# A change to a kernel

A Trainium2 kernel in raw Bass. Each change is traced through the code before it is run; then its result is given, and at the end why.

## The inputs

From the reference program:

~~~python
D_MODEL = 1024
BATCH = 1
SEQ = 256
DEPTH = 2
N_MIXERS = 2
N_RG_LAYERS = (DEPTH + 1) // 2
N_NSA_LAYERS = DEPTH // 2
RMS_EPS = 1e-6
D_FF = 4 * D_MODEL
D_RNN = D_MODEL
RG_BLOCKS = 4
RG_BLOCK_W = D_RNN // RG_BLOCKS
CONV_W = 4
RG_C = 8.0
N_HEADS = 16
HEAD_DIM = D_MODEL // N_HEADS
N_KV_GROUPS = 4
HEADS_PER_GROUP = N_HEADS // N_KV_GROUPS
CMP_LEN = 32
CMP_STRIDE = 16
CMP_RATIO = CMP_LEN // CMP_STRIDE
SLC_LEN = 64
N_SELECT = 16
WINDOW = 512
Q_BLOCK = 128
Q_COLS = N_HEADS * HEAD_DIM
KV_COLS = N_KV_GROUPS * HEAD_DIM
GATE_COLS = 3 * N_HEADS
NSA_IN_COLS = Q_COLS + 6 * KV_COLS + GATE_COLS
ALIBI_MAX = 8.0
NEG_INF = -1e30
FORCE_BONUS = 1e4
CHUNK = 64
N_A = DEPTH // 2
N_B = DEPTH - N_A
ALPHA = (2.0 * DEPTH) ** 0.25
BETA = (8.0 * DEPTH) ** -0.25
A_HEAD_DIM = 64
A_HEADS = D_MODEL // A_HEAD_DIM
LORA_W = 64
LORA_A = 64
LORA_G = 128
GN_EPS = 64e-5
B_HEAD_DIM = 64
B_HEADS = D_MODEL // (2 * B_HEAD_DIM)
SUBLN_EPS = 1e-5
REL_BUCKETS = 32
REL_MAX_DIST = 128
def setup_inputs(seed=0):
    out = dict(first_inputs(seed))
    for name, value in second_inputs(seed + 1).items():
        if name != "x":
            out[name + "_2"] = value
    return out
def setup_inputs(seed=0):
    import zlib
    import numpy as np
    out = dict(_drawn_inputs(seed))
    spreads = {}
    factors = {'norm_mix': 4.052,
     'norm_final': 2.861,
     'rg_b_a': 8.0,
     'rg_b_x': 8.0,
     'nsa_b_gate': 51.377,
     'nsa_pe_k': 60.474,
     'nsa_pe_v': 39.862,
     'a_w1_2': 5.345,
     'a_w2_2': 5.247,
     'a_a0_2': 6.697,
     'a_lnx_g_2': 16.612,
     'a_lnx_b_2': 44.118,
     'b_lam_2': 3.976,
     'b_subln_g_2': 5.523,
     'norm_ffn': 3.864}
    for name, (base, spread) in spreads.items():
        noise = np.random.default_rng([zlib.crc32(name.encode()), seed]).standard_normal(out[name].shape)
        drawn = base * np.exp(spread * noise) if base else spread * noise
        out[name] = __import__('jax').numpy.asarray(drawn.astype(out[name].dtype))
    for name, factor in factors.items():
        out[name] = (out[name] * factor).astype(out[name].dtype)
    return out
~~~

## The kernel

This version passes the check below. Parts that the changes do not touch are left out, as marked.

~~~python
import math
from contextlib import ExitStack
import concourse.bass as bass
import numpy as np
from concourse import mybir
P = 128
D = 1024
T = 256
NC = D // P
FF = 4 * D
TILE = 4096
RING = 3
# ... lines 13 to 21 left out
CMP_LEN, CMP_STRIDE = 32, 16
NCMP = T // CMP_STRIDE - 1
CH = 64
NT = T // CH
# ... lines 26 to 28 left out
FBLOCKS = FF // 512
NORMS = 9
def _mlp_tiles(layer):
    return [f"{kind}{layer}_{b}" for b in range(FBLOCKS) for kind in ("up", "down")]
TILE_ORDER = (
    ["rg_x0", "rg_x1", "rg_gates", "rg_y0", "rg_y1", "rg_o0", "rg_o1"] + _mlp_tiles(0)
    + ["nsa_v", "nsa_c", "nsa_q0", "nsa_w1", "nsa_q1", "nsa_k", "nsa_o0", "nsa_o1"] + _mlp_tiles(1)
    + ["rw_k0", "rw_k1", "rw_lora", "rw_r0", "rw_r1", "rw_v0", "rw_v1", "rw_o0", "rw_o1"] + _mlp_tiles(2)
# ... lines 37 to 43 stand in the diff
    if QUARTERS.get(_name, 4):
        SPLIT_AT[_name] = _n
        HIGH_SLOT[_name] = len(_order) % 2
        PAIR_BEFORE[_name] = _order[-2] if len(_order) > 1 else None
        _n += QUARTERS.get(_name, 4)
        _order.append(_name)
PARAM_COLS = [("conv_w", 32), ("conv_b", 8), ("b_a", 8), ("b_x", 8), ("lam", 8),
              ("b_gate", 1), ("pe", 2 * CMP_LEN), ("w2", 2 * DH),
# ... lines 52 to 67 left out
TURN, BANK, USE = {}, [], []
def _turns(name, n, first=None):
    TURN[name] = len(BANK)
# ... lines 71 to 109 left out
    TURN[_n] = len(BANK)
# ... lines 111 to 122 left out
for _n, _w in [("w_k", 4), ("w_h", 1), ("a_h", 1), ("g_h", 1), ("wa_z", 8), ("kk", 1), ("g_z", 4),
# ... lines 124 to 129 left out
for _t in range(NT):
# ... lines 131 to 134 left out
    if _t < NT - 1:
        _turns(("wkv_s", _t), 1, 3)
    _turns(("wkv_y", _t), 1, 4 + _t)
_turns(("wkv_turned", NT - 1), 1, 2)
# ... lines 139 to 154 left out
TURN_OF = {"rg_x0": ("rg_x0", 1), "rg_x1": ("rg_x1", 1), "rg_gates": (("rg_gates", 1), 3), "rg_y0": (("rg_y", 1), 0),
           "rg_y1": (("rg_y", 3), 0), "rg_o0": (("acc", 1, (1, 0)), 0), "rg_o1": (("acc", 1, (1, 1)), 0),
           "nsa_c": ("c_in", 1), "nsa_q0": (("q", 1), 0), "nsa_q1": (("q", 3), 0), "nsa_w1": ("c_hid", 0), "nsa_k": (("k", 1), 0),
           "nsa_v": ("v", 1), "nsa_o0": (("acc", 3, (1, 0)), 0), "nsa_o1": (("acc", 3, (1, 1)), 0),
           "rw_k0": ("w_k", 1), "rw_k1": ("w_k", 3), "rw_lora": ("g_z", 3), "rw_r0": (("w_r", 0), 1), "rw_r1": (("w_r", 1), 1),
           "rw_v0": ("w_v", 1), "rw_v1": ("w_v", 3), "rw_o0": (("acc", 5, (1, 0)), 0), "rw_o1": (("acc", 5, (1, 1)), 0),
           "da_q0": (("da_q", 1), 0), "da_q1": (("da_q", 3), 0), "da_k0": (("da_k", 1), 0), "da_k1": (("da_k", 3), 0),
           "da_v0": ("da_v", 1), "da_v1": ("da_v", 3), "da_o0": (("acc", 7, (1, 0)), 0), "da_o1": (("acc", 7, (1, 1)), 0)}
def build(nc, weights, params, consts, rows, heads, t5, x_in, out):
# ... lines 164 to 170 left out
    with ctx:
# ... lines 172 to 176 left out
        work = sb("work", [P, 17, NC * T])
# ... lines 178 to 184 left out
        def over(name, i, shape):
            return nc.alloc_sbuf_tensor_at(name, shape, f32r, offset=work_at + 4 * NC * T * i)
        psum = ctx.enter_context(nc.psum_tensor("psum", [P, 8, 512], f32))
        tv_dram = nc.dram_tensor("t5_bias", [8, 384], f32, kind="Internal").ap()
        low = nc.alloc_sbuf_tensor_at("w_low", [P, RING, TILE], f32r, offset=ring_at)
        high = over("w_high", 0, [P, 2, TILE])
        act_split = over("act_split", 4, [P, NC, 2, T])
        act_raw = work[:, 4:6, :].rearrange("p a f -> p (a f)").rearrange("p (c s t) -> p c s t", c=NC, s=2)
        JUNK, XN = 14, 15
        spread, head_cols = con[:, 0:T], con[:, T:T + 64]
        scales = work[:, 16, :].rearrange("p (r d) -> p r d", r=2)
        up_split = over("up_split", 6, [P, 4, 2, T])
# ... lines 197 to 202 left out
        xc_split = over("xc_split", 9, [P, NC, 2, T])
# ... lines 204 to 215 left out
        gate_split = over("gate_split", 14, [P, 2, NC * 48])
# ... lines 217 to 223 left out
        SM_NLAM, SM_GSUB, SM_LAM, SM_BGATE, SM_SP = 560, 562, 564, 566, 568
        SM_HALF_A, SM_HALF_X = 624, 632
        RW_MIX_K, RW_MIX_W, RW_MIX_A, RW_MIX_G = 4, 5, 6, 7
        RW_X8, RW_XX, RW_K, RW_KK, RW_SIG, RW_B, RW_G, RW_R, RW_TMP = 8, 9, 10, 11, 12, 13, 14, 15, 16
        RW_V, RW_VT, RW_P, RW_LC = 6, 7, 8, 9
        RW_X, RW_BT, RW_T1, RW_KT, RW_LM, RW_Y = 11, 12, 10, 16, 15, 13
        y_parts = [over("y_split_a", 10, [P, 4, 2, T]), over("y_split_b", 15, [P, 4, 2, T])]
        y_raws = [work[:, i, :].rearrange("p (c s t) -> p c s t", c=4, s=2) for i in (10, 15)]
# ... lines 232 to 237 stand in the diff
        rw_y = units(RW_Y)
        rw_ar = work[:, 4:6, :].rearrange("p a f -> p (a f)").rearrange("p (c n a t) -> p c n a t", c=NC, n=NT, a=2)
        rw_gk = work[:, 2:4, :].rearrange("p a f -> p (a f)").rearrange("p (c n t) -> p c n t", c=NC, n=NT)
        rw_gb = work[:, 8:10, :].rearrange("p a f -> p (a f)").rearrange("p (c n t) -> p c n t", c=NC, n=NT)
        rw_s = work[:, RW_X, 0:512].rearrange("p (c i) -> p c i", c=NC)
        rw_g = work[:, RW_X, 512:1024].rearrange("p (c i) -> p c i", c=NC)
        rw_u = work[:, RW_X, 1024:1536].rearrange("p (c i) -> p c i", c=NC)
        head_rstd = small[:, 0:T]
        lora_h = small[:, 0:512].rearrange("p (a t) -> p a t", a=2)
        rw_pc = small[:, 512:544].rearrange("p (c n) -> p c n", c=NC)
        DA_Q, DA_K, DA_V, DA_O, DA_SQ = 6, 7, 8, 14, 15
        da_v = work[:, DA_V, :].rearrange("p (k f) -> p k f", k=2)
        da_bias = work[:, 9, :].rearrange("p (h k) -> p h k", h=8)
# ... lines 251 to 256 left out
        def sig(name):
            if name not in sems:
                sems[name] = ctx.enter_context(nc.semaphore(name))
            return sems[name]
        ln_eps, gn_eps = nst[:, 18:19], nst[:, 38:39]
        slot_full = [sig(f"slot_full{i}") for i in range(RING)]
        bank_filled = sig("bank_filled")
# ... lines 264 to 270 left out
        def cst(name, parts=slice(0, P)):
# ... lines 272 to 275 left out
        def chunks(i):
            return work[:, i, :].rearrange("p (c t) -> p c t", c=NC)
# ... lines 278 to 281 left out
        def bank2(q, a=2):
            return psum[:, BANK[q], :].rearrange("p (a t) -> p a t", a=a)
        def half(i):
            return slice(64 * i, 64 * i + 64)
# ... lines 286 to 289 left out
        def tile_done(eng, name):
# ... lines 291 to 299 left out
            elif name == "rw_lora":
# ... lines 301 to 307 left out
            def done(self, ins, name):
                self.n[name] = self.n.get(name, 0) + 1
                self.last = name
                ins.then_inc(sig(name), 1)
# ... lines 312 to 319 left out
        def _(sp):
# ... lines 321 to 327 left out
            for quarter in range(4):
                f = slice(1024 * quarter, 1024 * quarter + 1024)
# ... lines 330 to 345 left out
        def _(pe):
            mm = nc.tensor.matmul
            def open_bank(q):
                if USE[q]:
                    pe.wait_ge(bank_taken[BANK[q]], USE[q])
            def idle(q, n):
                for _ in range(n):
                    mm(bank(q), view(zeros[:, 0:1], [[0, P]]), view(zeros[:, 0:1], [[0, 512]]), start=True, stop=True)
            def whole_tile(name):
                n = TILE_AT[name]
                pe.wait_ge(slot_full[n % RING], 16 * (n // RING + (1 if n % RING else 0)))
                return ring[:, n % RING, :]
            def split_tile(name):
                return high[:, HIGH_SLOT[name], :], low[:, TILE_AT[name] % RING, :]
# ... lines 360 to 369 left out
            def norm(i, th, warm=0, halves=(0, 1)):
                for n in halves:
                    q = TR[i][(th, n)]
                    open_bank(q)
                    if n == 0:
                        idle(q, warm)
                    pe.wait_ge(sig("normed"), 4 * i + 2 * th + n + 1)
                    for c in range(4):
                        at = 512 * n + P * c
                        src = x[:, th, at:at + P] if i >= 4 else buf(XN)[:, th * D + at:th * D + at + P]
                        last = nc.tensor.transpose(bank(q)[:, P * c:P * c + P], src, cst("ident"))
                    last.then_inc(bank_filled, 1)
            def project(name, q, src, ready=None, warm=0, beside=None, ms=range(4), second=None):
                turns = [q, second or q + 1]
                w_hi, w_lo = split_tile(name)
                for m in ms:
                    if m % 2 == 0:
                        open_bank(turns[m // 2])
                        if m == 0:
                            idle(q, warm)
                    for k in range(NC):
                        if m == 0 and k % 2 == 0:
                            quarter_in(name, k // 2)
                        if m == 0 and ready:
                            ready(k)
                        at = k * 512 + m * P
                        last = product(bank2(turns[m // 2])[:, m % 2, :], w_hi[:, at:at + P], w_lo[:, at:at + P],
                                       src[:, k, 0, :], src[:, k, 1, :], k == 0, k == NC - 1)
                        if beside:
                            beside(8 * m + k)
                    if m % 2:
                        last.then_inc(bank_filled, 1)
            def project_pairs(name, turns, ms=range(4)):
                w_hi, w_lo = split_tile(name)
                for m in ms[::2]:
                    q = turns[m // 2]
                    open_bank(q)
                    for k in range(NC):
                        if m == 0 and k % 2 == 0:
                            quarter_in(name, k // 2)
                        for sub in range(2):
                            at = k * 512 + (m + sub) * P
                            for w, a in ((w_hi, 0), (w_hi, 1), (w_lo, 0)):
                                last = mm(bank2(q)[:, sub, :], w[:, at:at + P], act_split[:, k, a, :],
# ... lines 414 to 433 stand in the diff
                    t = slice(P * th, P * th + P)
                    open_bank(q)
                    for k in ks:
                        if th == 0 and k % 2 == 0:
                            quarter_in(name, k // 2)
                        if ready:
                            ready(th, k)
                        f = slice(k * 512, k * 512 + 512)
                        mm(bank(q), src[:, k, 0, t], w_hi[:, f], start=(k == 0), stop=False)
                        mm(bank(q), src[:, k, 0, t], w_lo[:, f], start=False, stop=False)
                        last = mm(bank(q), src[:, k, 1, t], w_hi[:, f], start=False, stop=(k == NC - 1))
# ... lines 445 to 447 left out
            def first_tile(name, turns, i, beside):
                w_hi, w_lo = split_tile(name)
                for th, q in enumerate(turns):
                    t = slice(P * th, P * th + P)
                    open_bank(q)
                    for step in range(3 * NC):
                        k = step % NC
                        f = slice(k * 512, k * 512 + 512)
# ... lines 456 to 471 left out
            def project_out(name, i, src, ready=None, halves=(0, 1), ks=range(NC)):
# ... lines 473 to 475 left out
                for n in halves:
                    project_tokens(f"{name}{n}", [ACC[i][(th, n)] for th in range(2)], src,
                                   ready if n == 0 else None, front if n else None, ks)
# ... lines 479 to 503 left out
            def first_half(ready):
                def once(th, k):
                    if th == 0:
                        ready(k)
                return once
            def mlp(layer, warm):
# ... lines 510 to 525 left out
                idle(first, warm)
                first_tile(f"up{layer}_0", [first, first + 2], i, first_beside)
                for b in range(FBLOCKS):
# ... lines 529 to 559 left out
                    def down(m, th, n, pairs, start, stop):
                        for i, (a, w) in enumerate(pairs):
                            f = slice(m * D + n * 512, m * D + n * 512 + 512)
# ... lines 563 to 600 left out
            def project_high_first(name, q, ready):
                w_hi, w_lo = split_tile(name)
                def term(m, k, w, a, start=False, stop=False):
                    at = k * 512 + m * P
                    return mm(bank2(q + m // 2)[:, m % 2, :], w[:, at:at + P], act_split[:, k, a, :],
# ... lines 606 to 608 left out
                for k in range(NC):
                    if k % 2 == 0:
                        pe.wait_ge(weights_high, SPLIT_AT[name] + k // 2 + 1)
                    ready(k)
# ... lines 613 to 628 left out
            idle(TR[0][(0, 0)], 28)
# ... lines 630 to 632 left out
            idle(TURN["rg_x0"], 2)
# ... lines 634 to 673 left out
            w_cmp = whole_tile("nsa_w1")
# ... lines 675 to 694 left out
            project("nsa_q0", TURN[("q", 0)], act_split, beside=beside_first_queries, second=TURN[("q", 1)])
# ... lines 696 to 712 left out
            project("nsa_q1", TURN[("q", 2)], act_split, beside=beside_more_queries, ms=(0, 1))
            compressed_heads()
            project("nsa_q1", TURN[("q", 3)] - 1, act_split, ms=(2, 3))
# ... lines 716 to 718 left out
            for k in range(NC):
                f = slice(k * 48, k * 48 + 48)
# ... lines 721 to 724 left out
            def beside_keys(step):
# ... lines 726 to 740 left out
                if step == 8:
# ... lines 742 to 744 left out
                    for th in range(2):
                        last = nc.tensor.transpose(bank(q)[:, th * 48:th * 48 + 48], gate_rows[:, th * P:th * P + P],
                                                   cst("ident", slice(0, 48))[:, 0:48])
# ... lines 748 to 763 left out
            project("nsa_k", TURN[("k", 0)], act_split, beside=beside_keys, second=TURN[("k", 1)])
# ... lines 765 to 825 left out
            def lora_up(q, w, at, n, out_rows, src, ready):
                pe.wait_ge(sig("mixed"), 4 * ready - 4)
                open_bank(q)
                for k in range(NC):
                    last = mm(psum[out_rows, BANK[q], 0:T], w[:, at + k * n:at + k * n + n], src[:, k, :],
                              start=(k == 0), stop=(k == NC - 1))
                last.then_inc(bank_filled, 1)
            def lora_down(q0, w, at, rows, hid, hid_turn):
                read_out(pe, hid_turn)
                for m in range(NC):
# ... lines 836 to 838 left out
                    last = mm(bank2(q)[:, m % 2, :], w[rows, at + m * P:at + m * P + P], hid,
# ... lines 840 to 842 left out
            def head_sums(q0, src, ready=None, counts=None):
                for i in range(4):
                    q = q0 + i
                    if ready:
                        pe.wait_ge(sig(ready), counts[i])
                    open_bank(q)
                    mm(bank(q), cst("mean_head"), src[:, i * 512:i * 512 + 512],
                       start=True, stop=True).then_inc(bank_filled, 1)
            def head_rows(q, src):
                open_bank(q)
                for sub in range(2):
                    for g in range(4):
                        last = mm(psum[32 * g:32 * g + 32, BANK[q], 0:T], head_cols[:, 32 * sub:32 * sub + 32],
                                  src[:, 2 * g + sub, :], start=(sub == 0), stop=(sub == 1))
                last.then_inc(bank_filled, 1)
            def head_spread(q0):
                for g in range(4):
                    open_bank(q0 + g)
                for sub in range(2):
                    for g in range(4):
                        r = slice(32 * g, 32 * g + 32)
                        last = mm(bank2(q0 + g)[:, sub, :], spread[r, P * sub:P * sub + P], head_rstd[r, :],
# ... lines 865 to 867 left out
            def per_unit(q, c0, fn, width):
                open_bank(q)
                for c in range(c0, c0 + 512 // (NT * width)):
                    for tc in range(NT):
                        for hf in range(2):
                            at = ((c - c0) * NT + tc) * width
# ... lines 874 to 876 left out
            q = TURN["w_k"]
            w = whole_tile("rw_k0")
            open_bank(q)
            open_bank(q + 1)
            idle(q, 7)
            for th in range(2):
                t = slice(P * th, P * th + P)
                for m in range(4):
                    for k in range(NC):
                        if m == 0 and k % 2 == 0:
                            pe.wait_ge(sig("keys_mixed"), 4 * th + k // 2 + 1)
                        last = mm(bank2(q + m // 2)[:, m % 2, t], w[:, k * 512 + m * P:k * 512 + m * P + P],
                                  chunks(RW_MIX_K)[:, k, t], start=(k == 0), stop=(k == NC - 1))
                        if th == 0 and (m, k) in ((2, 1), (2, 3)):
# ... lines 891 to 897 stand in the diff
            open_bank(TURN["a_h"])
            for k in range(NC):
                for i, (name, src) in enumerate((("w_h", RW_MIX_W), ("a_h", RW_MIX_A))):
                    last = mm(psum[half(i), BANK[TURN[name]], 0:T], w[:, 512 * i + 64 * k:512 * i + 64 * k + 64],
                              chunks(src)[:, k, :], start=(k == 0), stop=(k == NC - 1))
                    if k == NC - 1:
                        last.then_inc(bank_filled, 1)
            lora_up(TURN["g_h"], w, 1024, 128, slice(0, 128), chunks(RW_MIX_G), 4)
            read_out(pe, TURN["w_h"])
            read_out(pe, TURN["a_h"])
            for m in range(NC):
                for i in range(2):
# ... lines 910 to 912 left out
                    last = mm(bank2(q)[:, m % 2, :], w[half(i), 2048 + m * P:2048 + m * P + P],
# ... lines 914 to 919 left out
            lora_down(TURN["g_z"], w, 3072, slice(0, 128), lora_h[:, 1, :], TURN["g_h"])
# ... lines 921 to 926 left out
            project("rw_r0", TURN[("w_r", 0)], act_split, r_in)
            pe.wait_ge(sig("kk_rstd"), 1)
            head_spread(TURN["kk_b"])
            project("rw_r1", TURN[("w_r", 1)], act_split)
            project("rw_v0", TURN["w_v"], v_split, v_in)
            project("rw_v1", TURN["w_v"] + 2, v_split)
            head_sums(TURN["bonus"], buf(RW_TMP), "rk_prod", [1, 1, 1, 1])
            def swap(src, by="diag"):
                return lambda hf, c, tc: (src[hf, c, tc * CH:tc * CH + CH], cst(by)[hf, :])
# ... lines 936 to 951 left out
            def merged(q, l, c0):
                open_bank(q)
                s = 1 << l
                for c in (c0, c0 + 1):
                    for tc in range(NT):
                        for hf in range(2):
                            at = ((c - c0) * NT + tc) * 32
# ... lines 959 to 986 left out
            for tc in range(NT):
# ... lines 988 to 1001 left out
                if tc < NT - 1:
                    state = TURN[("wkv_s", tc)]
                heads(q, [lambda hf, c: (rw_gk[hf, c, tc, 0:CH], units(RW_VT)[hf, c, tc, :])], True, tc == 0)
                heads(y, [lambda hf, c: (rw_gk[hf, c, tc, CH:2 * CH], units(RW_VT)[hf, c, tc, :])], True, False)
# ... lines 1006 to 1014 left out
                if tc < NT - 1:
# ... lines 1016 to 1019 left out
                if tc < NT - 1:
                    heads(state, [lambda hf, c: (units(RW_BT)[hf, c, tc, :], rw_u[hf, c, :])], False, True)
                heads(y, [lambda hf, c: (rw_gb[hf, c, tc, CH:2 * CH], rw_u[hf, c, :])], False, True)
            for n in range(2):
                w_hi, w_lo = split_tile(f"rw_o{n}")
                for th in range(2):
                    q, t = ACC[5][(th, n)], slice(P * th, P * th + P)
                    open_bank(q)
                    for k in range(NC):
# ... lines 1029 to 1032 left out
                        f = slice(k * 512, k * 512 + 512)
                        src = y_parts[k // 4]
                        mm(bank(q), src[:, k % 4, 0, t], w_hi[:, f], start=(k == 0), stop=False)
                        mm(bank(q), src[:, k % 4, 0, t], w_lo[:, f], start=False, stop=False)
                        last = mm(bank(q), src[:, k % 4, 1, t], w_hi[:, f], start=False, stop=(k == NC - 1))
                        if (n, th, k) == (0, 0, 4):
                            turn_heads(NT - 1)
# ... lines 1040 to 1056 left out
            def da_transposes(u, warm=0):
                q = TURN[("dpT", u)]
                open_bank(q)
                idle(q, warm)
# ... lines 1061 to 1090 left out
            def out_chunk(k, n=0):
# ... lines 1092 to 1094 left out
                f = slice(k * 512, k * 512 + 512)
                for th in range(2):
                    q = ACC[7][(th, n)]
                    t = slice(P * th, P * th + P)
# ... lines 1099 to 1105 left out
            project("da_q0", TURN[("da_q", 0)], act_split)
            project("da_k0", TURN[("da_k", 0)], act_split)
            project("da_q1", TURN[("da_q", 2)], act_split, beside=early_heads, second=TURN[("da_q", 3)])
            project("da_k1", TURN[("da_k", 2)], act_split, beside=lambda step: early_heads(32 + step),
# ... lines 1110 to 1146 left out
        def _(act):
# ... lines 1148 to 1152 left out
            def split(name, quarters=range(4)):
                n = TILE_AT[name]
                for quarter in quarters:
                    if n == 0:
                        act.wait_ge(sig(f"first_tile{quarter}"), 16)
                    elif quarter == 0:
                        act.wait_ge(slot_full[n % RING], 16 * (n // RING + (1 if n % RING else 0)))
                        if PAIR_BEFORE[name]:
                            tile_done(act, PAIR_BEFORE[name])
                    f = slice(1024 * quarter, 1024 * quarter + 1024)
                    A(high[:, HIGH_SLOT[name], f], ring[:, n % RING, f], ACT.Copy).then_inc(weights_high, 1)
# ... lines 1164 to 1223 left out
            def mlp(layer, next_tile):
# ... lines 1225 to 1228 left out
                def first_high(th):
                    q = TURN[("up", layer, 0)] + 1 + 2 * th
                    filled(q)
                    done(A(up_split[:, :, 0, P * th:P * th + P], bank2(q, 4), ACT.Copy), "first_high")
# ... lines 1233 to 1239 left out
                for b in range(1, FBLOCKS):
                    for m in range(4):
# ... lines 1242 to 1244 left out
                        if b < FBLOCKS - 1:
                            A(up_part[:, m, :], bank(q)[:, T:2 * T], ACT.Copy).then_inc(sig("up_cross"), 1)
# ... lines 1247 to 1249 left out
                        A(up_split[:, m, 0, :], up_sq[:, m, :], ACT.Copy).then_inc(sig("up_high"), 1)
# ... lines 1251 to 1254 left out
            def values_high(dst, src, i, ready, name):
                act.wait_ge(sig(ready), i + 1)
                done(A(dst[:, 2 * i:2 * i + 2, 0, :], src[:, 2 * i:2 * i + 2, 1, :], ACT.Copy), name)
# ... lines 1258 to 1264 left out
            def conv_in(i):
                q = TURN[f"rg_x{i // 2}"] + i % 2
                filled(q)
                A(rg_xp[:, 2 * i:2 * i + 2, 3:3 + T], bank2(q), ACT.Copy)
                for m in range(2):
                    c = 2 * i + m
                    ins = A(chunks(RG_XC)[:, c, :], bank2(q)[:, m, :], ACT.Identity, scale=col("conv_w", 24 + c),
                            bias=col("conv_b", c))
                taken(ins, q)
            def xc_high(i):
                act.wait_ge(sig("conv_done"), i + 1)
                done(A(xc_split[:, 2 * i:2 * i + 2, 0, :], chunks(RG_XC)[:, 2 * i:2 * i + 2, :], ACT.Copy), "xc_high")
# ... lines 1277 to 1282 left out
            taken(A(tv_rows[0:8, :], psum[0:8, BANK[q], 0:384], ACT.Copy), q)
# ... lines 1284 to 1291 left out
            def output_branch(i):
                q = TURN[("rg_y", i)]
                filled(q)
                taken(A(chunks(RG_Y)[:, 2 * i:2 * i + 2, :], bank2(q), ACT.Copy), q)
            def gates_in(i):
                for blk in (2 * i, 2 * i + 1):
                    for g, (dst, bias) in enumerate(((RG_R, "b_a"), (RG_I, "b_x"))):
                        q = TURN[("rg_gates", i)] + 2 * (blk % 2) + g
                        filled(q)
                        for m in range(2):
                            c = 2 * blk + m
                            ins = A(chunks(dst)[:, c, :], bank2(q)[:, m, :], ACT.Tanh, scale=0.5,
# ... lines 1304 to 1327 left out
            def branch_gelu(i):
                q = TURN[("rg_y", i)]
                filled(q)
                taken(A(chunks(RG_Y)[:, 2 * i:2 * i + 2, :], bank2(q), ACT.Gelu_apprx_tanh), q)
# ... lines 1332 to 1347 left out
            done(A(gate_split[:, 0, :], w_gate, ACT.Copy), "gate_high")
            for i in range(2):
                q = TURN["v"] + i
                filled(q)
                taken(A(nsa_v[:, i, :, :, :].rearrange("p b g d -> p (b g d)"), bank(q), ACT.Copy), q)
            split("nsa_q0")
            for kv in range(2):
                q = TURN["c_in"] + kv
                filled(q)
                taken(A(c_in[:, kv, :, :], bank2(q), ACT.Copy), q)
# ... lines 1358 to 1361 left out
            def queries(i):
                q = TURN[("q", i)]
                filled(q)
                taken(A(chunks(NSA_Q)[:, 2 * i:2 * i + 2, :], bank2(q), ACT.Copy, scale=DH ** -0.5), q)
# ... lines 1366 to 1383 left out
            def keys(i):
                q = TURN[("k", i)]
                filled(q)
                taken(A(nsa_k[:, :, i, :], bank2(q), ACT.Copy), q)
            keys(0)
            for j in range(12):
                if j == 2:
                    keys(1)
                    for i in range(2):
                        q = TURN["c_pT"] + i
                        filled(q)
                        taken(A(c_pT[:, i, :, :].rearrange("p c t -> p (c t)"), bank(q), ACT.Copy), q)
                if j >= 4:
                    q = TURN[("pv", j - 4)]
                    filled(q)
                    done(A(act_split[:, j - 4, 0, :], bank(q, T), ACT.Copy), "heads_high")
# ... lines 1400 to 1406 left out
                                ins = A(s, s, ACT.Exp, scale=-1.0, bias=small[:, SM_MAX + at:SM_MAX + at + 1],
                                        accum_out=small[:, SM_SUM + at:SM_SUM + at + 1])
                            done(ins, "probs")
                if 2 <= j <= 9:
                    q = TURN[("pT", j - 2)] + 3
                    filled(q)
                    taken(A(nsa_pT[:, (2 * j - 3) % 4, 1, :], bank(q, 384), ACT.Copy), q)
            split("nsa_o1")
# ... lines 1415 to 1420 stand in the diff
                taken(A(chunks(RW_K)[:, 2 * i:2 * i + 2, :], bank2(q), ACT.Copy), q)
            def keys_square(i):
                act.wait_ge(sig("kk_scaled"), i + 1)
                done(A(buf(RW_TMP)[:, i * 1024:i * 1024 + 1024], buf(RW_KK)[:, i * 1024:i * 1024 + 1024],
                       ACT.Square), "kk_sq")
            keys_out(0)
            keys_out(1)
            keys_square(0)
# ... lines 1429 to 1438 left out
            taken(A(lora_h[64:128, 0, :], psum[64:128, BANK[q], 0:T], ACT.Copy), q)
# ... lines 1440 to 1444 left out
            for i in range(4):
                for n, (dst, bias) in enumerate(((RW_SIG, "w0"), (RW_B, "a0"))):
                    q = TURN["wa_z"] + 2 * i + n
                    filled(q)
                    for c in (2 * i, 2 * i + 1):
                        ins = A(chunks(dst)[:, c, :], bank2(q)[:, c % 2, :], ACT.Sigmoid, bias=col(bias, c))
# ... lines 1451 to 1457 left out
            for i in range(4):
                q = TURN["g_z"] + i
                filled(q)
                taken(A(chunks(RW_G)[:, 2 * i:2 * i + 2, :], bank2(q), ACT.Copy), q)
# ... lines 1462 to 1468 left out
            def receptance(i):
                q = TURN[("w_r", i // 2)] + i % 2
                filled(q)
                taken(A(chunks(RW_R)[:, 2 * i:2 * i + 2, :], bank2(q), ACT.Copy), q)
# ... lines 1473 to 1477 left out
            split("rw_v1")
            filled(TURN["w_v"] + 3)
            for i in range(4):
                q = TURN["w_v"] + i
                taken(A(chunks(RW_V)[:, 2 * i:2 * i + 2, :], bank2(q), ACT.Copy), q)
            act.wait_ge(sig("decayed"), 4)
            for name, dst in (("vt", RW_VT), ("bt", RW_BT), ("kt", RW_KT)):
# ... lines 1485 to 1490 left out
                for i in range(4):
                    q = TURN[name] + i
                    filled(q)
                    taken(A(buf(dst)[:, i * 512:i * 512 + 512], bank(q), ACT.Copy), q)
            for l in range(1, LEVELS):
                for i in range(4):
                    q = TURN[("inv_t", l)] + i
                    filled(q)
                    taken(A(buf(RW_T1)[:, i * 512:i * 512 + 512], bank(q), ACT.Copy), q)
                if l < 5:
                    split("rw_o0", [l - 1])
                if l > 1:
                    act.wait_ge(sig("v_gated"), 1)
                    for c in (2 * l - 4, 2 * l - 3):
                        g = chunks(RW_G)[:, c, :]
                        done(A(g, g, ACT.Copy, scale=col("lnx_g", c)), "g_scaled")
            def heads_high(tc):
                for i in range(2):
                    act.wait_ge(sig("y_raw"), 2 * tc + i + 1)
                    t = slice(tc * CH, tc * CH + CH)
                    done(A(y_parts[i][:, :, 0, t], y_raws[i][:, :, 1, t], ACT.Copy), "y_high")
            for tc in range(NT):
                q = TURN[("wkv_g", tc)]
                filled(q)
                taken(A(rw_g.rearrange("p c i -> p (c i)"), bank(q), ACT.Copy), q)
                q = TURN[("wkv_u", tc)]
                filled(q)
                taken(A(rw_u.rearrange("p c i -> p (c i)"), bank(q), ACT.Copy), q)
# ... lines 1519 to 1528 left out
            heads_high(NT - 1)
# ... lines 1530 to 1534 left out
            def feature_major(name, dst, i, scale=1.0):
                q = TURN[(name, i)]
                filled(q)
                taken(A(chunks(dst)[:, 2 * i:2 * i + 2, :], bank2(q), ACT.Copy, scale=scale), q)
            for i in range(4):
                q = TURN["da_v"] + i
                filled(q)
                taken(A(da_v[:, i % 2, (i // 2) * 512:(i // 2) * 512 + 512], bank(q), ACT.Copy), q)
# ... lines 1543 to 1553 left out
            def turned(u):
# ... lines 1555 to 1558 left out
                taken(A(da_pT[:, u % 2, :], bank(q, 384), ACT.Copy), q)
            def head_normed(u):
# ... lines 1561 to 1572 left out
                for th in range(2):
                    ins = A(da_heads[:, u, th, :], bank(q)[:, th * P:th * P + P], ACT.Copy,
                            scale=small[:, SM_HR + 2 * u + th:SM_HR + 2 * u + th + 1])
                taken(ins, q)
            def out_high(u):
                q = TURN[("dot", u)]
                filled(q)
                done(A(act_split[:, u, 0, :], bank(q, T), ACT.Copy, scale=small[:, SM_GSUB:SM_GSUB + 1]), "o_high")
# ... lines 1581 to 1632 left out
        def _(dve):
# ... lines 1634 to 1640 left out
            def split(name, quarters=range(4)):
                n = TILE_AT[name]
                for quarter in quarters:
                    dve.wait_ge(weights_high, SPLIT_AT[name] + quarter + 1)
                    f = slice(1024 * quarter, 1024 * quarter + 1024)
                    V.tensor_tensor(low[:, n % RING, f], ring[:, n % RING, f],
                                    high[:, HIGH_SLOT[name], f].bitcast(f32), ALU.subtract).then_inc(weights_split, 1)
# ... lines 1648 to 1749 left out
            def mlp(layer, next_tile):
# ... lines 1751 to 1767 left out
                for b in range(1, FBLOCKS):
                    for m in range(4):
# ... lines 1770 to 1783 left out
                        V.tensor_tensor(up_split[:, m, 1, :], up_sq[:, m, :], up_split[:, m, 0, :].bitcast(f32),
                                        ALU.subtract).then_inc(sig("up_split"), 1)
# ... lines 1786 to 1789 left out
            def values_low(dst, src, i, ready, name):
                dve.wait_ge(sig(ready), i + 1)
# ... lines 1792 to 1824 left out
            def xc_low(i):
                dve.wait_ge(sig("xc_high"), i + 1)
                c = slice(2 * i, 2 * i + 2)
                done(V.tensor_tensor(xc_split[:, c, 1, :], chunks(RG_XC)[:, c, :], xc_split[:, c, 0, :].bitcast(f32),
                                     ALU.subtract), "xc_split")
# ... lines 1830 to 1847 left out
            def gated_input(i):
                s = slice(i * 1024, i * 1024 + 1024)
# ... lines 1850 to 1853 left out
            def decay_square(i):
                s = slice(i * 1024, i * 1024 + 1024)
# ... lines 1856 to 1867 left out
            def states(i):
                s = slice(i * 1024, i * 1024 + 1024)
# ... lines 1870 to 1877 left out
            def hy(i):
# ... lines 1879 to 1882 left out
                c = slice(2 * i, 2 * i + 2)
# ... lines 1884 to 1906 left out
            done(V.tensor_tensor(gate_split[:, 1, :], col("w_gate", 0, 8 * 48), gate_split[:, 0, :].bitcast(f32),
                                 ALU.subtract), "gate_split")
# ... lines 1909 to 1911 left out
            for kv in range(2):
                read_out(dve, TURN["c_in"] + kv)
                for c in range(2):
                    src = view(c_in[:, kv, c, :], [[1, CMP_LEN], [CMP_STRIDE, NCMP]])
                    pe_l = view(col("pe", kv * CMP_LEN), [[1, CMP_LEN], [0, NCMP]])
                    ins = V.tensor_tensor(c_blocks[:, kv, :, c * NCMP:(c + 1) * NCMP], src, pe_l, ALU.add)
# ... lines 1918 to 1920 left out
            step(V.tensor_tensor(nlam, small[:, SM_LAM + 1:SM_LAM + 2], small[:, SM_LAM:SM_LAM + 1], ALU.subtract))
# ... lines 1922 to 1928 left out
            for hf in range(2):
                q = TURN["c_v"] + hf
                filled(q)
                for i in range(4):
                    r = slice(32 * i, 32 * i + NCMP)
                    ins = V.tensor_copy(c_v[r, hf, :, :].rearrange("p c d -> p (c d)"), psum[r, BANK[q], 0:2 * DH])
                taken(ins, q)
            def pair_low(k):
                if k >= 0:
                    q = TURN[("pv", k)]
                    dve.wait_ge(sig("heads_high"), k + 1)
                    taken(V.tensor_tensor(act_split[:, k, 1, :], bank(q, T), act_split[:, k, 0, :].bitcast(f32),
                                          ALU.subtract), q)
            def logits(j):
# ... lines 1943 to 1946 left out
                for th in range(2):
# ... lines 1948 to 1950 left out
                    for hf in range(2):
# ... lines 1952 to 1954 left out
                        for br in range(2):
                            at = SM_MAX + (u % 6) * 4 + th * 2 + br
                            ins = V.tensor_tensor_reduce(nsa_s[:, u % 6, th, br, 0:nk], bank2(q)[:, br, 0:nk],
# ... lines 1958 to 1971 left out
            def compressed_logits():
# ... lines 1973 to 1982 left out
                done(V.tensor_tensor(c_s, c_s, view(cmax, [[1, 32], [0, NCMP]]), ALU.subtract), "c_logits")
# ... lines 1984 to 2026 left out
            def shift_keys(th, n):
                c, at = slice(4 * n, 4 * n + 4), P * th + (0 if th else 1)
                read_out(dve, TR[4][(th, n)])
                ins = V.tensor_tensor(chunks(RW_XX)[:, c, at:P * th + P], chunks(RW_X8)[:, c, at - 1:P * th + P - 1],
                                      chunks(RW_X8)[:, c, at:P * th + P], ALU.subtract)
# ... lines 2032 to 2035 left out
                settle()
                t = slice(P * th, P * th + P)
                for c in range(4 * n, 4 * n + 4):
                    ins = V.scalar_tensor_tensor(chunks(RW_MIX_K)[:, c, t], chunks(RW_XX)[:, c, t], col("mu", 16 + c),
                                                 chunks(RW_X8)[:, c, t], ALU.mult, ALU.add)
                    if c % 2:
                        done(ins, "keys_mixed")
# ... lines 2043 to 2048 stand in the diff
                                                 chunks(RW_X8)[:, c, :], ALU.mult, ALU.add)
                    if c % 2:
                        done(ins, name)
            mix(1, lambda c: chunks(RW_MIX_W)[:, c, :], "mixed")
            mix(4, lambda c: chunks(RW_MIX_A)[:, c, :], "mixed")
            mix(5, lambda c: chunks(RW_MIX_G)[:, c, :], "mixed")
            for c in range(NC):
                if c % 2 == 0:
                    read_out(dve, TURN["w_k"] + c // 2)
# ... lines 2058 to 2079 left out
            done(V.tensor_tensor(buf(RW_SIG), buf(RW_LC), buf(RW_SIG), ALU.subtract), "log_decay")
# ... lines 2081 to 2110 left out
            split("rw_v1")
# ... lines 2112 to 2123 left out
            for i in range(4):
                s = slice(512 * i, 512 * i + 512)
# ... lines 2126 to 2129 left out
            gram_mask = view(cst("gram_mask"), [[0, NT], [1, 2 * CH]])
            for c in range(NC):
                q = TURN["gram_b"] + c
                filled(q)
                taken(V.tensor_tensor(rw_gb[:, c, :, :], bank2(q, NT), gram_mask, ALU.mult), q)
# ... lines 2135 to 2143 left out
            def turn_blocks(i):
                f = slice(512 * i, 512 * i + 512)
# ... lines 2146 to 2148 left out
            for c in range(NC):
                q = TURN["gram_k"] + c
                filled(q)
                taken(V.tensor_tensor(rw_gk[:, c, :, :], bank2(q, NT), gram_mask, ALU.mult), q)
# ... lines 2153 to 2170 left out
            def heads_out(tc, i):
                q = TURN[("wkv_turned", tc)]
                c, t = slice(4 * i, 4 * i + 4), slice(tc * CH, tc * CH + CH)
# ... lines 2174 to 2176 left out
                ins = V.tensor_tensor(raw, bank2(q, NC)[:, c, :], chunks(RW_G)[:, c, t], ALU.mult)
# ... lines 2178 to 2183 left out
            def heads_low(tc):
                for i in range(2):
                    dve.wait_ge(sig("y_high"), 2 * tc + i + 1)
                    t = slice(tc * CH, tc * CH + CH)
                    done(V.tensor_tensor(y_parts[i][:, :, 1, t], y_raws[i][:, :, 1, t],
                                         y_parts[i][:, :, 0, t].bitcast(f32), ALU.subtract), "y_split")
            for tc in range(NT):
                if tc < NT - 1:
# ... lines 2192 to 2199 left out
                    done(V.tensor_tensor(rw_s, rw_s, view(rw_pc[:, :, tc:tc + 1], [[NT, NC], [0, CH]]), ALU.mult),
# ... lines 2201 to 2211 left out
                taken(V.tensor_tensor(y_norm, bank2(q, NC), view(y_var[:, tc, :], [[1, NC], [0, CH]]), ALU.mult), q)
            split("rw_o1", [0])
            for i in range(2):
                heads_out(NT - 1, i)
            heads_low(NT - 1)
# ... lines 2217 to 2229 left out
            def head_logits(u):
                if u >= 4:
                    filled(TURN[("dpT", u - 4)])
                for sub in range(2):
                    q = TURN[("dscore", u)] + sub
                    filled(q)
                    for th in range(2):
                        f = slice(P * th, P + T * th)
# ... lines 2238 to 2298 left out
        def _(pool):
# ... lines 2300 to 2356 left out
            pool.wait_ge(bank_filled, TURN[("wkv_y", NT - 2)] + 1)
            load_rows(5)
            next_rows(6)
            src = bass.AP(tv_dram.tensor, 1, [[1, P], [384, 8], [1, T]])
            pool.dma_start(da_bias, src).then_inc(sig("bias_in"), 16)
# ... lines 2362 to 2486 left out
~~~

## The check

Each version is built for the chip and then run in the instruction-level simulator with its race detector on. The run must end, and the outputs must be finite and agree with the reference within bounds. A version can fail by a data race, a semaphore race, a deadlock, NaN or inf, wrong values, a read of memory that it has not written, or a refusal by the build. The simulator fills memory that was never written with NaN and refuses most reads of bytes that still belong to an earlier tile.

## Change 1, to the kernel above

~~~diff
--- before.py
+++ after.py
@@ -37,7 +37,7 @@
     + ["da_v0", "da_v1", "da_q0", "da_k0", "da_q1", "da_k1", "da_o0", "da_o1"] + _mlp_tiles(3))
 NTILES = len(TILE_ORDER)
 TILE_AT = {name: n for n, name in enumerate(TILE_ORDER)}
-QUARTERS = {"nsa_w1": 0, "rw_lora": 0, "rw_k0": 0, "rw_k1": 0}
+QUARTERS = {"nsa_w1": 0, "rw_lora": 0, "rw_k0": 0}
 SPLIT_AT, HIGH_SLOT, PAIR_BEFORE = {}, {}, {}
 _n, _order = 0, []
 for _name in TILE_ORDER:
@@ -232,6 +232,7 @@
         y_norm = work[:, RW_X, 1536:2048].rearrange("p (c i) -> p c i", c=NC)
         y_var = small[:, 256:288].rearrange("p (n c) -> p n c", n=NT)
         v_split = over("v_split", 6, [P, NC, 2, T])
+        k_split = over("k_split", 12, [P, NC, 2, T])
         v_raw = work[:, 6:8, :].rearrange("p a f -> p (a f)").rearrange("p (c s t) -> p c s t", c=NC, s=2)
         def units(i):
             return work[:, i, :].rearrange("p (c n t) -> p c n t", c=NC, n=NT)
@@ -414,20 +415,6 @@
                                           start=(k == 0 and sub == 0 and a == 0 and w is w_hi),
                                           stop=(k == NC - 1 and w is w_lo), skip_group_check=True)
                     last.then_inc(bank_filled, 1)
-            def project_whole(name, q, src, ready=None, warm=0):
-                w = whole_tile(name)
-                for m in range(4):
-                    if m % 2 == 0:
-                        open_bank(q + m // 2)
-                        if m == 0:
-                            idle(q, warm)
-                    for k in range(NC):
-                        if m == 0 and ready:
-                            ready(k)
-                        last = mm(bank2(q + m // 2)[:, m % 2, :], w[:, k * 512 + m * P:k * 512 + m * P + P],
-                                  src[:, k, :], start=(k == 0), stop=(k == NC - 1))
-                    if m % 2:
-                        last.then_inc(bank_filled, 1)
             def project_tokens(name, turns, src, ready=None, beside=None, ks=range(NC)):
                 w_hi, w_lo = split_tile(name)
                 for th, q in enumerate(turns):
@@ -891,7 +878,8 @@
                             norm(4, 1, halves=(k // 2,))
                     if th and m % 2:
                         last.then_inc(bank_filled, 1)
-            project_whole("rw_k1", TURN["w_k"] + 2, chunks(RW_MIX_K))
+            project("rw_k1", TURN["w_k"] + 2, k_split,
+                    lambda k: k % 2 or pe.wait_ge(sig("k_split"), k // 2 + 1))
             w = whole_tile("rw_lora")
             pe.wait_ge(sig("mixed"), 8)
             open_bank(TURN["w_h"])
@@ -1415,6 +1403,11 @@
             norm(3, "up1_0")
             mlp(1, None)
             norm(4)
+            split("rw_k1")
+            for i in range(4):
+                act.wait_ge(sig("keys_mixed"), 4 + i + 1)
+                done(A(k_split[:, 2 * i:2 * i + 2, 0, :], chunks(RW_MIX_K)[:, 2 * i:2 * i + 2, :], ACT.Copy),
+                     "k_high")
             def keys_out(i):
                 q = TURN["w_k"] + i
                 filled(q)
@@ -2043,6 +2036,12 @@
             norm(4, beside=lambda n: shift_keys(0, n))
             shift_keys(1, 0)
             shift_keys(1, 1)
+            split("rw_k1")
+            for i in range(4):
+                dve.wait_ge(sig("k_high"), i + 1)
+                c = slice(2 * i, 2 * i + 2)
+                done(V.tensor_tensor(k_split[:, c, 1, :], chunks(RW_MIX_K)[:, c, :],
+                                     k_split[:, c, 0, :].bitcast(f32), ALU.subtract), "k_split")
             def mix(i, dst, name):
                 for c in range(NC):
                     ins = V.scalar_tensor_tensor(dst(c), chunks(RW_XX)[:, c, :], col("mu", 8 * i + c),
~~~

### Trace

1. The hunks, in order.
   - `QUARTERS` loses `"rw_k1": 0`. `rw_k1` therefore enters `_order`, and `SPLIT_AT` and `HIGH_SLOT` shift for every later split tile.
   - `k_split` is laid over work buffers 12 and 13, shape [P, 8, 2, 256].
   - `project_whole` is deleted.
   - PE calls `project("rw_k1", TURN["w_k"] + 2, k_split, ...)` with waits on `k_split`.
   - ACT gets `split("rw_k1")` and four Copies that count `k_high`.
   - DVE gets `split("rw_k1")` and four subtracts that count `k_split`.

2. Handshake counts. `keys_mixed` is incremented on odd c, twice per `shift_keys(th, n)`, so th=0 gives 1..4 and th=1 gives 5..8.
   - ACT trip i=0 waits for 5 (chunks 0,1 of th=1), i=1 for 6, and i=3 for 8. DVE wrote the th=0 halves earlier and their increments lie below these values, so both time halves are covered.
   - DVE waits `k_high` 1..4. PE waits `k_split` 1, 2, 3, 4 at k=0, 2, 4, 6 and skips the odd k, where `k % 2` is truthy.
   - Chunk pair 2i, 2i+1 matches each wait. The counts close.

3. Can the new waits form a circle?
   - ACT waits on DVE's `shift_keys`, which is placed before DVE's new block. DVE then waits `weights_high` and `k_high`, both supplied by ACT before `keys_out(0)`.
   - PE needs neither for `rw_k0`. Its embedded `norm(4, 1, ...)` sits at th=0, ahead of `project`.
   - ACT's first wait on a `w_k` bank comes after `k_high` is complete.
   - `project` opens `w_k+2` and then waits for k_split, which does not depend on `keys_out`. No circle is visible. What the banks of the norm turns last held is left out.

4. Operands and bytes of `k_split`.
   - One work buffer is 2048 floats. 8*2*256 = 4096 floats fill buffers 12 and 13 exactly. `RW_MIX_K` is 4, `RW_X8` 8, `RW_XX` 9, `RW_K` 10 and `RW_KK` 11, so none overlap.
   - `RW_SIG`=12 and `RW_B`=13 are written by ACT's Sigmoid after `filled(q)` on `wa_z`. Those matmuls come after `rw_k1` on PE, and the Trainium skill's TensorE page says MATMULs complete in program order. The reuse is ordered.
   - Both new instructions read and write SBUF only, and both start at partition 0. The subtract has the same form as `xc_low`, with both inputs in the first quadrant. Legal.

5. Removed waits. `project_whole` took `whole_tile`'s `slot_full` wait with it. `split_tile` has no wait, but `project` calls `quarter_in(name, k // 2)`, and ACT's split waits `slot_full` first. `TURN_OF` already contains `"rw_k1": ("w_k", 3)`, so `tile_done` has a turn to use. The left-out body of `tile_done` is not guessed at.

6. Now the parity, by hand. `_order` before the rw tiles holds rg 7, mlp0 8*2 = 16, nsa 8-1 = 7 and mlp1 16: 46 in total.
   - Before: rw_r0 46, rw_r1 47, rw_v0 48, rw_v1 49, rw_o0 50, rw_o1 51. `rw_o0` had slot 0 and `rw_o1` slot 1.
   - After: rw_k1 46 (slot 0), rw_r0 47 (1), rw_r1 48 (0), rw_v0 49 (1), rw_v1 50 (0), rw_o0 51 (1), rw_o1 52 (0).
   - `high = over("w_high", 0, [P, 2, TILE])` puts slot 0 in work buffers 0 and 1, and slot 1 in buffers 2 and 3.

7. Does anything else live in buffers 2 and 3 while `rw_o0` is split? `rw_gk = work[:, 2:4, :]...` is exactly slot 1. DVE fills it with `V.tensor_tensor(rw_gk[:, c, :, :], bank2(q, NT), gram_mask, ALU.mult)`. PE reads it in every scan trip: `rw_gk[hf, c, tc, 0:CH]` and `rw_gk[hf, c, tc, CH:2 * CH]`, tc = 0..3.
   ACT issues `if l < 5: split("rw_o0", [l - 1])` inside the inverse levels, before the scan.
   - l=1 writes floats 0..1023 of slot 1. One c of `rw_gk` is 4*128 = 512 floats, so that is c=0,1.
   - l=2 writes c=2,3. l=4 writes c=6,7.
   All of `rw_gk` shares its bytes with `rw_o0`'s high part. Before the change these writes fell in buffers 0 and 1.

8. Is there a wait that keeps the two uses apart? The split waits for `slot_full` and `tile_done(act, PAIR_BEFORE)`. The pair is now index 49, `rw_v0`, whose matmuls are finished long before. Nothing in it waits for the scan.
   Both contents are needed later: PE reads `rw_gk` during the scan, and `w_hi` of `rw_o0` after it. One location cannot hold both, so one reader gets foreign numbers on any schedule.

9. Is it a race or an ordered overwrite?
   - PE's scan reads come after the inverse levels. PE must receive `RW_T1` from ACT at each later level, and ACT issues each quarter between two such evacuations. The last quarter, l=4, precedes any later level's evacuation. The reads therefore look ordered after the overwrites.
   - DVE's `gram_k` evacuations stand before its printed scan work. The later quarters follow level results that DVE probably produces after them.
   - For quarter 0 the order against `gram_k` c=0,1 depends on whether `inv_t` turns reopen banks that `gram_k` used. The bank table and lines 2153 to 2170 are left out. A write-write race there is possible but not shown.

10. Values if ordered. The scan multiplies masked Gram entries replaced by rounded output weights. These are finite numbers, written and small. The state and `y` are then wrong throughout the third mixer, and the residual carries this onward. The scan could enlarge them, but weights of ordinary size over four chunks give no clear path to inf.

11. The other shifted tiles. `rw_v1` in slot 0 and `rw_v0` in slot 1 are both consumed before the `gram_k` turns. `rw_o1` in slot 0 meets no printed user of buffers 0 and 1. The da tiles flip parity too, but the printed da buffers start at 6. Nothing further is seen.

12. Weighing. The new handshake closes. The unmentioned parity flip puts `rw_o0`'s high part on top of the live `rw_gk`, which is a certain loss of data. The visible chain mostly orders the overwrite between the DVE write and the PE read, so finite wrong values are the likeliest first report. A data race on the first quarter against the `gram_k` evacuation ranks second. The forecast is failure by wrong values.

Verdict before the run: it gives wrong values (chance of passing: 4 in 100).

### Result

The version read memory that it had not written, or went out of bounds.

~~~text
RuntimeError: Attempt to read data for sbuf tensor work (id: 7) accessed memory that's potentially conflicting with
  - w_high_50 (line 186, 
~~~

## Trying a fix

Step 7 found it: the conflicting `w_high_50` is `high`, made through `over` at line 186, and the refused `work` read is most likely PE's read of `rw_gk` after `rw_o0` moved to slot 1. The cut message names no reader. Later tiles need their old slots back.

~~~diff
--- before.py
+++ after.py
@@ -43,4 +43,6 @@
 for _name in TILE_ORDER:
     if QUARTERS.get(_name, 4):
+        if _name == "rw_k1":
+            _order.append(_order[-2])
         SPLIT_AT[_name] = _n
         HIGH_SLOT[_name] = len(_order) % 2
~~~

A repeated `up1_7` entry gives `rw_k1` slot 1 behind `down1_7`. `rw_r0` keeps slot 0 behind `up1_7`, `rw_r1` keeps slot 1 and now waits for `rw_k1`, and every later tile regains its old parity, so `rw_o0` leaves `rw_gk` alone. Quarter counts stay unchanged. The risks are an unprinted user of buffers 2 and 3 before the first `rw_r1` split, an unprinted user of `_order`, or a second fault around `k_split`; none is visible, so passing is likely. Chance of passing: 80 in 100.

The patched version passed the check.

The pass confirms that the slot shift was the fault. The patched version was not run on a chip. The patch cures it: `rw_o0` returns to slot 0, apart from `rw_gk`, and `rw_k1` stays split. It gives up the earlier pair: `rw_k1` now waits for `down1_7` instead of `up1_7`. Setting `HIGH_SLOT` and `PAIR_BEFORE` for `rw_k1` outright, outside `_order`, would be enough only if the split of the next tile in its slot is still ordered behind `rw_k1`. Which instruction made the refused read stays unproven. The patch moves `rw_k1` and every later tile at once, so the pass alone does not single out `rw_o0` and `rw_gk`; the printed code shows that pair, and other users of buffers 0 to 3 may stand in left-out lines.

## Why change 1 failed

The deciding rule comes from the check text: most reads of bytes that still belong to another tensor are refused. Before the change, the fixed `2:4` of `rw_gk` agreed with the alternation: slot 1 last held `rw_v1`, already consumed, and `rw_o0` went to slot 0.

A chip would be harmed: Gram products and output weights are both still needed in the same bytes, so one is lost (not run).

The trace in hindsight. Steps 6 to 8 hold on recount and reach the cause. Step 10 went wrong for this check: "The scan multiplies masked Gram entries replaced by rounded output weights. These are finite numbers". It assumed that the simulator would carry out that read. Step 9 had already placed the overwrite before the PE read, and the two went through different tensors, `high` and `work`, so the read itself stops the run before any output is compared. Finite wrong values describe the chip better than this check.

Step 12 repeated the error in its ranking. The second fault of step 9, a possible race between quarter 0 and the `gram_k` writes, was never shown. In the patched version `rw_gk` and `rw_o0` lie in different slots, so that pair is gone.

To carry over. When a change adds a tile to an alternating slot order, recompute the slot of every later tile and compare it with each buffer laid at a fixed index over those slots. If an overwrite through one tensor precedes a read through another, expect this simulator to refuse most such reads before values are compared.
